# A change to a kernel

A Trainium2 kernel in raw Bass. Each change is traced through the code before it is run; then its result is given, and at the end why.

## The inputs

From the reference program:

~~~python
D_MODEL = 2048
BATCH = 1
SEQ = 256
DEPTH = 1
D_MIX = D_MODEL
D_DIFF = D_MIX // 2
D_HGRN = D_MIX - D_DIFF
DIFF_HEAD_DIM = 128
DIFF_QK_DIM = DIFF_HEAD_DIM // 2
N_DIFF_HEADS = D_DIFF // DIFF_HEAD_DIM
HGRN_HEAD_DIM = 128
N_HGRN_HEADS = D_HGRN // HGRN_HEAD_DIM
HGRN_CHUNK = 64
Q_BLOCK = 128
NUM_BUCKETS = 32
MAX_DISTANCE = 128
N_EXPERTS = 16
N_GROUPS = 4
EXPERTS_PER_GROUP = N_EXPERTS // N_GROUPS
TOP_K = 2
D_EXPERT = D_MODEL // 4
N_MOD = 6
EPS = 1e-6
IN_COLS = 3 * D_DIFF + 4 * D_HGRN
SPLITS = [D_DIFF, 2 * D_DIFF, 3 * D_DIFF, 3 * D_DIFF + D_HGRN, 3 * D_DIFF + 2 * D_HGRN, 3 * D_DIFF + 3 * D_HGRN]
kernel_name = "hybrid_diffattn_hgrn2_groupedmoe_adaln"
_drawn_inputs = setup_inputs
def setup_inputs(seed: int = 0) -> dict:
    key = jax.random.key(seed)
    ks = jax.random.split(key, 24)
    f32 = jnp.float32
    nrm = lambda k, shape, s: jax.random.normal(k, shape, f32) * s
    return {
        "x": nrm(ks[0], (BATCH, SEQ, D_MODEL), 1.0),
        "c": nrm(ks[1], (BATCH, D_MODEL), 1.0),
        "w_in": nrm(ks[2], (DEPTH, D_MODEL, IN_COLS), D_MODEL ** -0.5),
        "w_out": nrm(ks[3], (DEPTH, D_MIX, D_MODEL), D_MIX ** -0.5),
        "attn_norm": 1.0 + nrm(ks[4], (DEPTH, D_MODEL), 0.02),
        "ffn_norm": 1.0 + nrm(ks[5], (DEPTH, D_MODEL), 0.02),
        "w_ada": nrm(ks[6], (DEPTH, D_MODEL, N_MOD * D_MODEL), 0.2 * D_MODEL ** -0.5),
        "b_ada": nrm(ks[7], (DEPTH, N_MOD * D_MODEL), 0.02),
        "lambda_q1": nrm(ks[8], (DEPTH, DIFF_QK_DIM), 0.1),
        "lambda_k1": nrm(ks[9], (DEPTH, DIFF_QK_DIM), 0.1),
        "lambda_q2": nrm(ks[10], (DEPTH, DIFF_QK_DIM), 0.1),
        "lambda_k2": nrm(ks[11], (DEPTH, DIFF_QK_DIM), 0.1),
        "diff_subln": 1.0 + nrm(ks[12], (DEPTH, DIFF_HEAD_DIM), 0.02),
        "hgrn_lb": 1.0 + nrm(ks[13], (DEPTH, D_HGRN), 0.1),
        "hgrn_norm": 1.0 + nrm(ks[14], (DEPTH, HGRN_HEAD_DIM), 0.02),
        "rel_bias": nrm(ks[15], (NUM_BUCKETS, 2 * N_DIFF_HEADS), 0.5),
        "w_router": nrm(ks[16], (D_MODEL, N_EXPERTS), D_MODEL ** -0.5),
        "b_router": nrm(ks[17], (N_EXPERTS,), 0.01),
        "w_gate": nrm(ks[18], (DEPTH, N_EXPERTS, D_MODEL, D_EXPERT), D_MODEL ** -0.5),
        "w_up": nrm(ks[19], (DEPTH, N_EXPERTS, D_MODEL, D_EXPERT), D_MODEL ** -0.5),
        "w_down": nrm(ks[20], (DEPTH, N_EXPERTS, D_EXPERT, D_MODEL), D_EXPERT ** -0.5),
        "final_norm": 1.0 + nrm(ks[21], (D_MODEL,), 0.02),
    }
def setup_inputs(seed=0):
    import zlib
    import numpy as np
    out = dict(_drawn_inputs(seed))
    spreads = {}
    factors = {'attn_norm': 8.0,
     'ffn_norm': 4.635,
     'lambda_q1': 5.792,
     'lambda_k1': 8.0,
     'lambda_q2': 8.0,
     'lambda_k2': 3.996,
     'diff_subln': 8.0,
     'hgrn_norm': 8.0,
     'b_router': 8.0,
     'final_norm': 2.761}
    for name, (base, spread) in spreads.items():
        noise = np.random.default_rng([zlib.crc32(name.encode()), seed]).standard_normal(out[name].shape)
        drawn = base * np.exp(spread * noise) if base else spread * noise
        out[name] = __import__('jax').numpy.asarray(drawn.astype(out[name].dtype))
    for name, factor in factors.items():
        out[name] = (out[name] * factor).astype(out[name].dtype)
    return out
~~~

## The kernel

This version passes the check below. Parts that the changes do not touch are left out, as marked.

~~~python
import math
from contextlib import ExitStack
import numpy as np
import concourse.bass as bass
from concourse import mybir
F32 = mybir.dt.float32
I32 = mybir.dt.int32
U8 = mybir.dt.uint8
ALU = mybir.AluOpType
ACT = mybir.ActivationFunctionType
AX = mybir.AxisListType.X
P = 128
# ... lines 13 to 15 left out
KT = D // P
PANEL = 512
# ... lines 18 to 21 left out
NH = D_DIFF // HD
GH = PANEL // HD
NG = NH // GH
# ... lines 25 to 41 left out
BIAS_W = 3 * P
COL_QD, COL_KD, COL_VD = 0, D_DIFF, 2 * D_DIFF
# ... lines 44 to 50 stand in the diff
    ident = np.eye(P, dtype=np.float32)
    before = (n[:, None] < n[None, :]).astype(np.float32)
    slot = np.broadcast_to(np.tile(np.arange(CAP), 2)[None, :], (P, P)).astype(np.float32)
    rank = np.broadcast_to(np.concatenate([NE - np.arange(NE), NGRP - np.arange(NGRP)])[None, :], (P, NE + NGRP))
    consts = np.concatenate([ident, before, slot, rank.astype(np.float32)], axis=1)
    masks = []
    for half in LEVELS:
# ... lines 58 to 81 left out
    def link(self, ins):
        self.step(ins)
        self.wait()
    def enter(self, i, per):
        self.before, self.per, self.outer = self.n, per, self.turns
# ... lines 87 to 91 left out
def build_program(nc, x, c, w_in, w_out, attn_norm, ffn_norm, w_ada, b_ada, lambda_q1, lambda_k1, lambda_q2,
                  lambda_k2, diff_subln, hgrn_lb, hgrn_norm, rel_bias, w_router, b_router, w_gate, w_up, w_down,
                  final_norm, consts, masks, onehot, out):
    with ExitStack() as ctx:
        def sb(name, shape, dt=F32):
            return ctx.enter_context(nc.sbuf_tensor(name, shape, dt))
        def sem(name):
            return ctx.enter_context(nc.semaphore(name))
        SLOT = 8 * PANEL
        ring = sb("ring", [P, 6, SLOT])
        res = sb("res", [P, NT, D])
        hT = sb("hT", [P, KT, SEQ])
        mixT = sb("mixT", [P, KT, SEQ])
        gates_bc = sb("gates_bc", [P, 2 * D])
        work = sb("work", [P, 7168])
        cst = sb("cst", [P, 3 * P + NE + NGRP])
# ... lines 108 to 115 stand in the diff
        cols = sb("cols", [P, N_ROWS])
        bcols = sb("bcols", [P, 64])
        mod = sb("mod", [P, 64])
        a_mul = sb("a_mul", [P, 2 * KT])
        lb = sb("lb", [P, 5, NH])
        lam = sb("lam", [1, 4, QK])
        lams = sb("lams", [1, 8])
        stat = sb("stat", [P, 64])
# ... lines 124 to 126 left out
        waiter = sb("waiter", [1, 2 * len(LEVELS)])
        ident = cst[:, 0:P]
        before = cst[:, P:2 * P]
# ... lines 130 to 138 left out
        panelv = lambda s: ring[:, s, :].rearrange("p (k n) -> p k n", n=PANEL)
        dbuf = [work[:, 0:1024], work[:, 1024:2048]]
        zbuf = [work[:, 2048:3072], work[:, 3072:4096]]
        sc_diag = work[:, 4096:5120]
        sc_off = work[:, 5120:5632]
        ohb = work[:, 5632:6656]
        sbuf = work[:, 0:1536].rearrange("p (b s n) -> p b s n", b=2, s=2)
        bias = work[:, 1536:3072].rearrange("p (b s n) -> p b s n", b=2, s=2)
        aT = work[:, 3072:4608].rearrange("p (h n) -> p h n", h=GH)
        odb = work[:, 4608:5632]
# ... lines 149 to 155 stand in the diff
        xe = work[:, 0:2048].rearrange("p (k s) -> p k s", k=KT)
        ys = work[:, 2048:4096]
        sel = work[:, 4096:4352].rearrange("p (m s) -> p m s", m=NT)
        selg = work[:, 4352:4608].rearrange("p (m s) -> p m s", m=NT)
        selT = work[:, 4608:4864]
        hid = work[:, 4864:5376]
        hidT = work[:, 5376:5888].rearrange("p (f s) -> p f s", f=FT)
# ... lines 163 to 184 left out
        bank = [ctx.enter_context(nc.psum_tensor(f"bank{b}", [P, PANEL], F32)) for b in range(8)]
        pw = bank[0:4]
        acc, aux = bank[4], bank[5]
# ... lines 188 to 192 left out
        full = [sem(f"slot{s}_full") for s in range(4)]
        free = {s: sem(f"slot{s}_free") for s in (0, 2)}
        efull = [sem(f"expert_slot{s}_full") for s in range(6)]
        efree = [sem(f"expert_slot{s}_free") for s in range(6)]
        ada_a, ada_b = sem("ada_panel_a_done"), sem("ada_panel_b_done")
        ada_copied = sem("ada_row_copied")
        aux_full, aux_read = sem("aux_full"), sem("aux_read")
# ... lines 200 to 202 left out
        cact_ready = sem("cact_ready")
        lam_ready = sem("lambda_ready")
        brow_ready, brow_saved = sem("bias_row_ready"), sem("bias_row_saved")
# ... lines 206 to 239 left out
        c_dve, c_pool, c_rounds = sem("vector_steps"), sem("gpsimd_steps"), sem("vector_round_steps")
        block = ctx.enter_context(nc.Block())
        ADA0 = 4
        WIN_G, WIN_A = 3 * GH + NT, 2 * GH + NT
        WIN_ALL = NG * (WIN_G + WIN_A)
        AUX_G = 8
        AUX_A = AUX_G + 6 * NG
        AUX_O = AUX_A + 9 * NG
        HX_G = [11, 10]
# ... lines 249 to 252 left out
        GIVEN = 1
# ... lines 254 to 256 left out
        def _(sp):
# ... lines 258 to 261 left out
            def load(w, s, half, col, row=None):
                sp.dma_start(panelv(s), w_rows(w, (half if row is None else row) * 8 * P, col)).then_inc(full[s], 16)
            with sp.Fori(0, ADA0) as i:
                for pair, done in ((0, ada_a), (1, ada_b)):
                    col = (2 * i + pair) * PANEL
                    sp.wait_ge(free[2 * pair], GIVEN + i)
                    load(w_ada, 2 * pair, 0, col)
                    sp.wait_ge(done, GIVEN + i)
                    load(w_ada, 2 * pair + 1, 1, col)
            sp.wait_ge(ada_b, GIVEN + ADA0)
            with sp.Fori(0, NG) as i:
                for t, (wcol, nbanks) in enumerate(((COL_FH, 0), (COL_QH, GH), (COL_GH, 2 * GH), (COL_IH, 3 * GH))):
                    n = 4 * i + t
                    acol = 3 * D + n * PANEL
                    sp.wait_ge(free[0], GIVEN + ADA0 + n)
                    load(w_ada, 0, 0, acol)
                    sp.wait_ge(ada_a, GIVEN + ADA0 + n)
                    load(w_ada, 1, 1, acol)
                    sp.wait_ge(free[2], GIVEN + ADA0 + n)
# ... lines 281 to 283 left out
            with sp.Fori(0, NG) as j:
                for t, (wcol, nbanks) in enumerate(((COL_QD, 0), (COL_KD, GH), (COL_VD, 2 * GH))):
                    n = ADA0 + 4 * NG + 3 * j + t
                    acol = (8 + 3 * j) * PANEL if t == 0 else (8 + t + 11 * j) * PANEL
                    sp.wait_ge(free[0], GIVEN + n)
                    load(w_ada, 0, 0, acol)
                    sp.wait_ge(ada_a, GIVEN + n)
                    load(w_ada, 1, 1, acol)
                    sp.wait_ge(free[2], GIVEN + n)
                    load(w_in, 2, 0, wcol + j * PANEL)
                    sp.wait_ge(win_done, GIVEN + WIN_G * NG + WIN_A * j + nbanks)
                    load(w_in, 3, 1, wcol + j * PANEL)
            n = ADA0 + 4 * NG + 3 * NG
            for t in range(2):
                acol = (22 + t) * PANEL
                sp.wait_ge(free[0], GIVEN + n + t)
                load(w_ada, 0, 0, acol)
                sp.wait_ge(ada_a, GIVEN + n + t)
                load(w_ada, 1, 1, acol)
                sp.wait_ge(free[2], GIVEN + n + t)
# ... lines 304 to 309 left out
            sp.wait_ge(free[0], GIVEN + n + 2)
            load(w_out, 0, 1, 2 * PANEL)
            sp.wait_ge(ada_a, GIVEN + n + 2)
            load(w_out, 1, 0, 2 * PANEL)
            sp.wait_ge(free[2], GIVEN + n + 2)
# ... lines 315 to 317 left out
            def expert_loads(n, e, first):
# ... lines 319 to 329 left out
                for k, (w, q, s, released, value) in enumerate(plan):
# ... lines 331 to 336 left out
                    if first:
                        if k == 0:
                            sp.wait_ge(free[0], GIVEN + n_slot0)
                        if k == 1:
                            sp.wait_ge(wout_done, 3 * NT)
                        if k == 2:
                            sp.wait_ge(free[2], GIVEN + n_slot0)
                        if k == 3:
                            sp.wait_ge(wout_done, 4 * NT)
                        if k == 4:
                            sp.wait_ge(diff_out, GIVEN + NG)
# ... lines 348 to 369 left out
        def _(pool):
# ... lines 371 to 374 left out
            pool.tensor_tensor(stat[:, 2:4], stat[:, 2:4], half.to_broadcast([P, NT]), ALU.pow).then_inc(rstd_ready, 1)
            pool.wait_ge(brow_ready, 1)
            pool.dma_start(bias_rows.ap(), work[0:2 * NH, 6656:6656 + BIAS_W]).then_inc(brow_saved, 16)
            with pool.Fori(0, NG) as i:
                ch.enter(i, 1)
                pool.wait_ge(b_ready, i + 1)
                for lv, n in enumerate(LEVELS[1:] + [P]):
                    dt = dbuf[lv % 2]
                    if lv >= 2:
                        pool.wait_ge(z_ready, 8 * i + lv - 1)
# ... lines 385 to 403 left out
            pool.wait_ge(brow_saved, 16)
            pool.wait_ge(hgrn_out, GIVEN + NG)
# ... lines 406 to 413 left out
            for k in range(2, 4):
                pool.wait_ge(var_ready, k)
                pool.tensor_tensor(stat[:, 2:4], stat[:, 2:4], half.to_broadcast([P, NT]), ALU.pow).then_inc(rstd_ready, 1)
        @block.tensor
        def _(pe):
            def mm(o, lhsT, rhs, start=True, stop=True):
                return pe.matmul(o, lhsT, rhs, start=start, stop=stop)
            pe.wait_ge(s_small, 16 * 17)
            pe.wait_ge(s_const, 1)
            pe.transpose(aux[:, 0:N_ROWS], rows[:, :], ident[0:N_ROWS, 0:N_ROWS]).then_inc(pre_t, 1)
            pe.transpose(acc[:, 0:64], brows[:, :], ident[0:64, 0:64]).then_inc(pre_t, 1)
            mm(hx[1][0:2 * NH, 0:BIAS_W], relb[:, :], work[0:BUCKETS + 1, 6656 - BIAS_W:6656]).then_inc(pre_t, 1)
            pe.wait_ge(lam_ready, 1)
            mm(hx[0][:, 0:1], ones[0:1, :], lams[0:1, 4:5]).then_inc(pre_t, 1)
# ... lines 428 to 436 left out
            pe.wait_ge(cact_ready, 1)
            pe.wait_ge(pre_v, 6)
            pe.wait_ge(brow_ready, 1)
            def ada(n, s, filled, done):
                pe.wait_ge(ada_copied, GIVEN + n)
                for half in range(2):
                    pe.wait_ge(full[s + half], filled)
                    for k in range(8):
                        q = k % 4
# ... lines 446 to 461 stand in the diff
                    wp = panelv(2 + half)
                    order = [(k, b) for k in range(8) for b in range(GH)] if half == 0 else \
                            [(k, b) for b in range(GH) for k in range(8)]
                    for at, (k, b) in enumerate(order):
                        if half == 0 and k == 0:
                            pe.wait_ge(win_read, GIVEN + banks[b])
                        ins = mm(pw[b][:, 0:SEQ], wp[:, k, b * P:(b + 1) * P], hT[:, 8 * half + k, :],
                                 start=half == 0 and k == 0, stop=half == 1 and k == 7)
                        if half and k == 7:
                            ins.then_inc(win_done, 1)
                        elif half == 0 and at == len(order) - 1:
                            ins.then_inc(free[2], 1)
                        if at % 8 == 7 and hooks:
                            hooks.pop(0)()
                for hook in hooks:
                    hook()
            def project(filled, banks, hooks):
                for half in range(2):
                    pe.wait_ge(full[2 + half], filled)
# ... lines 481 to 483 left out
                    for at, (k, m) in enumerate(order):
# ... lines 485 to 490 left out
                        elif half == 0 and at == len(order) - 1:
                            ins.then_inc(free[2], 1)
# ... lines 493 to 496 left out
            def norm_sums(outs, use, square):
                for q in range(2):
                    for b in range(2):
                        pe.wait_ge(hx_read[b], GIVEN + outs[b] + q + 1)
                    pe.wait_ge(aux_read, GIVEN + use + q)
                    for h in range(2):
# ... lines 503 to 512 stand in the diff
                if lv == 0:
                    pe.wait_ge(win_read, GIVEN + WIN_G * i + 2 * GH)
                else:
                    pe.wait_ge(z_ready, 8 * i + lv)
                for b in range(2):
                    pe.wait_ge(hx_read[b], GIVEN + HX_G[b] * i + lv)
                    for h in range(2):
                        for m in range(NT):
                            at = (2 * b + h) * SEQ + m * P
                            o = hx[b][:, h * SEQ + m * P:h * SEQ + (m + 1) * P]
                            ins = mm(o, (kh if lv == 0 else z)[:, at:at + P], (qh if lv == 0 else z)[:, at:at + P])
                    ins.then_inc(hx_full[b], 1)
            def level_across(i):
                z = zbuf[1]
                pe.wait_ge(z_ready, 8 * i + 8)
                pe.wait_ge(hx_read[0], GIVEN + HX_G[0] * i + 8)
                for h in range(GH):
                    ins = mm(hx[0][:, h * P:(h + 1) * P], z[:, h * SEQ:h * SEQ + P], z[:, h * SEQ + P:(h + 1) * SEQ])
                ins.then_inc(hx_full[0], 1)
            with pe.Fori(0, NG) as i:
# ... lines 533 to 549 stand in the diff
                    pe.wait_ge(hx_read[b], GIVEN + HX_G[b] * i + 9 - b + h // 2)
                    o = hx[b]
                    vv = toks(vh)[:, :, h * HD:(h + 1) * HD]
# ... lines 553 to 559 stand in the diff
                for s in range(2):
                    r = slice(s * QK, (s + 1) * QK)
                    q, k = heads(qd)[r, h, :], heads(kd)[r, h, :]
                    mm(hx[s][:, 0:SEQ], q[:, P:SEQ], k)
                    mm(hx[s][:, SEQ:SEQ + P], q[:, 0:P], k[:, 0:P]).then_inc(hx_full[s], 1)
            def probs_T(j, h, use):
                pe.wait_ge(a_ready, GH * j + h + 1)
                pe.wait_ge(aux_read, GIVEN + use)
                for at, col in ((0, 2 * P), (P, 0), (2 * P, P)):
                    ins = pe.transpose(aux[:, at:at + P], amix[:, col:col + P], ident)
                ins.then_inc(aux_full, 1)
            with pe.Fori(0, NG) as j:
# ... lines 572 to 598 stand in the diff
                    mm(o[:, 0:P], vv[:, 0, :], aT[:, h, 0:P])
                    mm(o[:, P:SEQ], vv[:, 0, :], aT[:, h, P:2 * P], stop=False)
                    mm(o[:, P:SEQ], vv[:, 1, :], aT[:, h, 2 * P:3 * P], start=False).then_inc(hx_full[b], 1)
                norm_sums([hx_base[b] + HX_A * j + 4 for b in range(2)], a0 + 7, osq_d)
            def out_project(n, s, filled, read):
                pe.wait_ge(win_read, GIVEN + WIN_ALL)
                pe.wait_ge(wout_read, read)
                for half in range(2):
                    pe.wait_ge(full[s + half], filled)
                    if half:
                        pe.wait_ge(diff_out, GIVEN + NG)
                    else:
                        pe.wait_ge(hgrn_out, GIVEN + NG)
# ... lines 612 to 614 left out
                    for at, (k, m) in enumerate(order):
                        kk = k if half else 8 + k
                        ins = mm(pw[2 * (n % 2) + m][:, :], mixT[:, kk, m * P:(m + 1) * P], wp[:, k, :],
                                 start=half == 0 and k == 0, stop=half == 1 and k == 7)
                        if half and k == 7:
                            ins.then_inc(wout_done, 1)
                        elif half == 0 and at == len(order) - 1:
# ... lines 622 to 631 stand in the diff
            pe.wait_ge(aux_read, GIVEN + AUX_O + 2)
            pe.wait_ge(wout_read, 8)
            for q in range(KT // 2):
                for k in range(2):
                    for m in range(NT):
                        ins = pe.transpose(bank[q][:, k * SEQ + m * P:k * SEQ + (m + 1) * P],
                                           xn2[:, m, (2 * q + k) * P:(2 * q + k + 1) * P], ident)
# ... lines 639 to 654 left out
            mm(bank[2][:, 2 * NE:3 * NE], ones[:, :], chosen[:, 1, :], start=False).then_inc(rt_pe, 1)
            def experts(n, r):
# ... lines 657 to 671 left out
                for o, slots, fills, done in ((acc, (0, 1, 2, 3), (1, 1, 1, 1), gate_done), (aux, (4, 5, 0, 1), (1, 1, 2, 2), up_done)):
                    pe.wait_ge(hid_ready, GIVEN + n)
                    for q, (s, f) in enumerate(zip(slots, fills)):
# ... lines 675 to 682 left out
                        ins.then_inc(done if q == 3 else efree[s], 1)
# ... lines 684 to 704 left out
                for m in range(NT):
                    for dc in range(NP_D):
                        if m:
                            pe.wait_ge(sc_read, GIVEN + 8 * n + dc + 1)
                        mm(pw[dc][:, :], selT[:, m * P:(m + 1) * P], ys[:, dc * PANEL:(dc + 1) * PANEL]).then_inc(sc_done, 1)
# ... lines 710 to 718 left out
        def _(act):
# ... lines 720 to 739 left out
            for m in range(NT):
                act.activation(xn[:, m, :], res[:, m, :], ACT.Square, accum_out=stat[:, m:m + 1]).then_inc(sumsq, 1)
            act.wait_ge(pre_t, 1)
            act.activation(cols[:, :], aux[:, 0:N_ROWS], ACT.Copy).then_inc(pre_v, 1)
            act.wait_ge(pre_v, 1)
            act.activation(stat[:, 24:24 + KT], cols[:, ROW_C:ROW_C + KT], ACT.Exp, scale=-1.0).then_inc(pre_v, 1)
            act.wait_ge(pre_t, 2)
            act.activation(bcols[:, :], acc[:, 0:64], ACT.Copy).then_inc(pre_v, 1)
            act.wait_ge(pre_t, 3)
            act.activation(work[0:2 * NH, 6656:6656 + BIAS_W], hx[1][0:2 * NH, 0:BIAS_W], ACT.Copy).then_inc(brow_ready, 1)
# ... lines 750 to 754 left out
            act.activation(stat[:, 4:5], hx[0][:, 0:1], ACT.Copy, scale=-1.0).then_inc(pre_v, 1)
            for q in range(0, KT // 2, 2):
                act.wait_ge(xt_full, q + 1)
# ... lines 758 to 764 stand in the diff
            backwards = lambda t: t.rearrange("p (c n) -> p c n", n=P)[:, :, ::-1]
            def copy_banks(w0, dst):
                for b in range(GH):
                    act.wait_ge(win_done, GIVEN + w0 + b + 1)
                    act.activation(dst[:, b * SEQ:(b + 1) * SEQ], pw[b][:, 0:SEQ], ACT.Copy).then_inc(win_read, 1)
            def copy_queries(w0, dst):
                for b in range(GH):
                    act.wait_ge(win_done, GIVEN + w0 + b + 1)
                    act.activation(dst[:, b * SEQ:(b + 1) * SEQ].rearrange("p (c n) -> p c n", n=P),
                                   backwards(pw[b][:, 0:SEQ]), ACT.Copy, scale=float(QK) ** -0.5).then_inc(win_read, 1)
            def copy_values(w0, dst):
                for m in range(NT):
                    act.wait_ge(win_done, GIVEN + w0 + m + 1)
                    act.activation(toks(dst)[:, m, :], pw[m][:, :], ACT.Copy).then_inc(win_read, 1)
            def head_outputs(used, dst, square):
                for h in range(GH):
                    b = h % 2
                    act.wait_ge(hx_full[b], used[b] + h // 2 + 1)
                    at = slice(h * SEQ, (h + 1) * SEQ)
                    act.activation(dst[:, at], hx[b][:, 0:SEQ], ACT.Copy)
                    act.activation(square[:, at], hx[b][:, 0:SEQ], ACT.Square).then_inc(hx_read[b], 1)
            def rstd(read, n, src, dst):
                act.wait_ge(aux_read, GIVEN + read)
                act.activation(dst, src, ACT.Ln).then_inc(or_log, 1)
                act.wait_ge(or_log, n + 1)
# ... lines 790 to 808 stand in the diff
                    if n < CHUNK:
                        act.activation(d, d, ACT.Exp).then_inc(e_ready, 1)
                    elif n == CHUNK:
# ... lines 812 to 814 left out
                    else:
                        d4, b4 = (t.rearrange("p (h c n) -> p h c n", c=4, n=CHUNK) for t in (d, bh))
                        act.activation(d4[:, :, 0:2, :], d4[:, :, 0:2, :], ACT.Exp)
# ... lines 818 to 841 stand in the diff
                        for q, (at, n) in enumerate(((0, SEQ), (SEQ, P))):
                            v = sbuf[:, h % 2, s, at:at + n]
# ... lines 844 to 858 stand in the diff
                n, m = q // NT, q % NT
                act.wait_ge(res_ready, q + 1)
                act.activation(work[:, q * PANEL:(q + 1) * PANEL], res[:, m, n * PANEL:(n + 1) * PANEL], ACT.Square,
                               accum_out=stat[:, 52 + m * NP_D + n:53 + m * NP_D + n]).then_inc(sumsq, 1)
# ... lines 863 to 871 left out
            act.activation(lt, bank[0][0:NE, 0:SEQ], ACT.Copy).then_inc(rt_act, 1)
            act.wait_ge(rt_dve, 1)
            act.activation(prob, prob, ACT.Exp).then_inc(rt_act, 1)
            def experts(n):
# ... lines 876 to 883 left out
                act.activation(selT, hx[0][:, 0:SEQ], ACT.Copy).then_inc(m_read[0], 1)
# ... lines 885 to 887 left out
                act.activation(hidT[:, :, :], hx[1][:, :].rearrange("p (f s) -> p f s", f=FT), ACT.Copy).then_inc(m_read[1], 1)
                for dc in range(2):
                    act.wait_ge(y_done, 4 * n + dc + 1)
                    act.activation(ys[:, dc * PANEL:(dc + 1) * PANEL], pw[dc][:, :], ACT.Copy).then_inc(y_act, 1)
# ... lines 892 to 900 left out
            for m in range(NT):
                act.activation(xn2[:, m, :], res[:, m, :], ACT.Square, accum_out=stat[:, m:m + 1]).then_inc(sumsq, 1)
        @block.vector
        def _(dve):
            ch = Chain(dve, c_dve)
            tt, ts, stt = dve.tensor_tensor, dve.tensor_scalar, dve.scalar_tensor_tensor
# ... lines 907 to 917 left out
            ts(stat[:, 2:4], stat[:, 0:2], 1.0 / D, EPS, ALU.mult, ALU.add).then_inc(var_ready, 1)
            dve.wait_ge(s_small, 16 * 17)
            dve.tensor_copy(msk[:, :, :].rearrange("p l n -> p (l n)"), work[:, 0:len(LEVELS) * P]).then_inc(mask_ready, 1)
# ... lines 921 to 923 left out
            for m in range(NT):
                ts(xn[:, m, :], res[:, m, :], stat[:, 2 + m:3 + m], None, ALU.mult).then_inc(xn_ready, 1)
            dve.wait_ge(pre_v, 1)
            lbc = cols[:, ROW_LB:ROW_LB + NH]
            tt(lb[:, 0, :], lbc, lbc, ALU.subtract).then_inc(pre_d, 1)
# ... lines 929 to 935 stand in the diff
            ch.link(dve.reciprocal(lb[:, 2, :], lb[:, 1, :]))
            ch.link(tt(lb[:, 3, :], lb[:, 1, :], lb[:, 2, :], ALU.mult))
            ch.link(tt(lb[:, 4, :], lb[:, 3, :], lb[:, 3, :], ALU.subtract))
            ch.link(ts(lb[:, 4, :], lb[:, 4, :], 0.0, None, ALU.max))
            ch.step(ts(lb[:, 0, :], lb[:, 4, :], -1.0, 1.0, ALU.mult, ALU.add))
            ch.link(ts(cols[:, ROW_SUB:ROW_SUB + 1], cols[:, ROW_SUB:ROW_SUB + 1], 1.0 - LAMBDA_INIT, None, ALU.mult))
            for q in range(1, KT // 2, 2):
                dve.wait_ge(xt_full, q + 1)
# ... lines 944 to 951 stand in the diff
            dve.wait_ge(aux_read, GIVEN + AUX_G)
            dve.wait_ge(pre_v, 3)
            ch.link(tt(mod[:, 0:2 * KT], mod[:, 0:2 * KT], bcols[:, 0:2 * KT], ALU.add))
            ch.link(stt(a_mul[:, 0:KT], mod[:, KT:2 * KT], 1.0, cols[:, ROW_AN:ROW_AN + KT], ALU.add, ALU.mult))
            dve.wait_ge(xt_a, KT // 4)
            dve.wait_ge(xt_v, KT // 4)
# ... lines 958 to 970 stand in the diff
                    ch.link(dve.reciprocal(zbuf[n], zbuf[n]))
                for h in range(GH):
                    hd = i * GH + h
                    at = slice(h * SEQ, (h + 1) * SEQ)
                    ts(kh[:, at], zbuf[1][:, at], lb[:, 0, bass.ds(hd, 1)], None, ALU.mult)
                    ch.step(ts(dbuf[0][:, at], zbuf[0][:, at], lb[:, 0, bass.ds(hd, 1)], lb[:, 4, bass.ds(hd, 1)], ALU.mult, ALU.add))
# ... lines 977 to 989 stand in the diff
                    tt(z4[:, :, 0, :], k4[:, :, 0, :], d4[:, :, 0, :], ALU.mult)
                    tt(z4[:, :, 1, :], q4[:, :, 1, :], d4[:, :, 1, :], ALU.mult).then_inc(z_ready, 1)
                def keep(level):
                    for b in range(2):
                        dve.wait_ge(hx_full[b], HX_G[b] * i + level + 1)
                        dst = sc_diag[:, b * 4 * P:(b + 1) * 4 * P].rearrange("p (q n) -> p q n", n=P)
                        ch.step(dve.memset(waiter[:, 2 * level + b:2 * level + b + 1], 0.0))
                        own = msk[:, level:level + 1, :].to_broadcast([P, 4, P])
                        dve.copy_predicated(dst, own, hx[b][:, :].rearrange("p (q n) -> p q n", n=P)).then_inc(hx_read[b], 1)
                halves = LEVELS[1:] + [P]
                dve.wait_ge(mask_ready, 1)
# ... lines 1001 to 1012 stand in the diff
                ts(ohb, gh, -CLAMP, None, ALU.max).then_inc(g_clamped, 1)
                dve.wait_ge(g_exp, i + 1)
# ... lines 1015 to 1024 stand in the diff
                ch.link(tt(ohb, ohb, dbuf[1], ALU.mult))
                tt(mixT[:, bass.ds(NH + GH * i, GH), :].rearrange("p h t -> p (h t)"), ohb, gh, ALU.mult).then_inc(hgrn_out, 1)
                ch.leave(NG)
            dve.wait_ge(s_bload, 32)
            def add_gate(use, col):
                dve.wait_ge(aux_full, use + 1)
                g = gates_bc[:, bass.ds(col, PANEL)]
                tt(g, aux[:, :], g, ALU.add).then_inc(aux_read, 1)
# ... lines 1033 to 1040 stand in the diff
                    for s in range(2):
                        dve.wait_ge(hx_full[s], hx_base[s] + HX_A * j + h + 1)
                        tt(sbuf[:, b, s, :], hx[s][:, 0:3 * P], bias[:, b, s, :], ALU.add).then_inc(hx_read[s], 1)
                    for s in range(2):
                        dve.wait_ge(hx_read[s], GIVEN + hx_base[s] + HX_A * j + h + 1)
# ... lines 1046 to 1056 stand in the diff
                    for q, (at, n) in enumerate(((0, SEQ), (SEQ, P))):
# ... lines 1058 to 1064 stand in the diff
                dve.wait_ge(or_ready, NG + j + 1)
                for b in range(2):
                    dve.wait_ge(hx_read[b], GIVEN + hx_base[b] + HX_A * (j + 1))
                stt(mixT[:, bass.ds(GH * j, GH), :].rearrange("p h t -> p (h t)"), odb, cols[:, ROW_SUB:ROW_SUB + 1],
                    rs_d, ALU.mult, ALU.mult).then_inc(diff_out, 1)
# ... lines 1070 to 1075 stand in the diff
                dve.wait_ge(wout_done, q + 1)
                if q:
                    dve.wait_ge(res_ready, q)
                tt(tmp, pw[2 * (n % 2) + m][:, :], gates_bc[:, at], ALU.mult).then_inc(wout_read, 1)
                dve.wait_ge(wout_read, q + 1)
                tt(res[:, m, at], res[:, m, at], tmp, ALU.add).then_inc(res_ready, 1)
# ... lines 1082 to 1085 left out
            ts(stat[:, 2:4], stat[:, 0:2], 1.0 / D, EPS, ALU.mult, ALU.add).then_inc(var_ready, 1)
            dve.wait_ge(rstd_ready, 2)
            dve.wait_ge(res_ready, NT * NP_D)
            for m in range(NT):
                ts(xn2[:, m, :], res[:, m, :], stat[:, 2 + m:3 + m], None, ALU.mult).then_inc(xn_ready, 1)
# ... lines 1091 to 1147 left out
            dve.tensor_copy(count_i[0:1, 0:1], stat[0:1, 5:6]).then_inc(routed, 1)
# ... lines 1149 to 1156 left out
            def experts(n, e, ch):
# ... lines 1158 to 1165 left out
                ts(hid, acc[:, :], -CLAMP, None, ALU.max).then_inc(gate_clamped, 1)
# ... lines 1167 to 1171 left out
                tt(hid, aux[:, :], hid, ALU.mult).then_inc(hid_ready, 1)
                dve.wait_ge(m_full[0], 3 * n + 3)
                select(e + 2)
                for dc in range(2, NP_D):
                    dve.wait_ge(y_done, 4 * n + dc + 1)
                    dve.tensor_copy(ys[:, dc * PANEL:(dc + 1) * PANEL], pw[dc][:, :]).then_inc(y_dve, 1)
                for q in range(NT * NP_D):
# ... lines 1179 to 1182 left out
                    tt(ytmp, pw[dc][:, :], gates_bc[:, D + dc * PANEL:D + (dc + 1) * PANEL], ALU.mult).then_inc(sc_read, 1)
# ... lines 1184 to 1205 left out
            dve.nop().then_inc(moe_out, 1)
            dve.wait_ge(sumsq, 2 * NT + NT * NP_D)
            ts(stat[:, 2:4], stat[:, 0:2], 1.0 / D, EPS, ALU.mult, ALU.add).then_inc(var_ready, 1)
            dve.wait_ge(rstd_ready, 3)
            dve.wait_ge(fn_loaded, 16)
            for m in range(NT):
                stt(res[:, m, :], res[:, m, :], stat[:, 2 + m:3 + m], fnorm, ALU.mult, ALU.mult).then_inc(out_ready, 1)
# ... lines 1213 to 1232 left out
~~~

## The check

Each version is built for the chip and then run in the instruction-level simulator with its race detector on. The run must end, and the outputs must be finite and agree with the reference within bounds. A version can fail by a data race, a semaphore race, a deadlock, NaN or inf, wrong values, a read of memory that it has not written, or a refusal by the build. The simulator fills memory that was never written with NaN and refuses most reads of bytes that still belong to an earlier tile.

## Change 1, to the kernel above

~~~diff
--- before.py
+++ after.py
@@ -44,7 +44,7 @@
 COL_QH = 3 * D_DIFF
 COL_FH, COL_IH, COL_GH = COL_QH + D_HGRN, COL_QH + 2 * D_HGRN, COL_QH + 3 * D_HGRN
 LEVELS = [0, 32, 16, 8, 4, 2, 1, 64]
-PER_HGRN, PER_DIFF, PER_EXPERTS = 28, 24, 11
+PER_HGRN, PER_DIFF, PER_EXPERTS = 28 + 4 * 14, 24 + 3 * 14, 11
 ROW_C, ROW_AN, ROW_FN, ROW_LB, ROW_SUB, ROW_HN, N_ROWS = 0, 16, 32, 48, 56, 57, 58
 def shape_constants():
     n = np.arange(P)
@@ -108,8 +108,8 @@
         msk = sb("msk", [P, len(LEVELS), P], U8)
         ones = sb("ones", [P, P])
         mean_w = sb("mean_w", [P, P])
+        ccol = sb("ccol", [P, KT])
         cact = sb("cact", [P, KT, 32])
-        arow = sb("arow", [P, PANEL])
         resets = sb("resets", [P, SEQ])
         rows = sb("rows", [N_ROWS, P])
         brows = sb("brows", [64, P])
@@ -149,7 +149,8 @@
         amix = work[:, 5632:6016]
         osq_d = work[:, 0:1024]
         rs_d = work[:, 5632:6656]
-        tmp = work[:, 6656:7168]
+        tmp = work[:, 4608:5120]
+        arow = [sb("arow", [P, PANEL])[:, :], work[:, 6656:7168]]
         xn = mixT[:, :, :].rearrange("p k t -> p (k t)").rearrange("p (m n) -> p m n", m=NT)
         xn2 = hT[:, :, :].rearrange("p k t -> p (k t)").rearrange("p (m n) -> p m n", m=NT)
         h2T = mixT
@@ -446,16 +447,14 @@
                         ins = mm(acc[32 * q:32 * q + 32, :], cact[:, 8 * half + k, :], panelv(s + half)[:, k, :],
                                  start=half == 0 and k < 4, stop=half == 1 and k >= 4)
                     ins.then_inc(done if half else free[s], 1)
-            def ada_columns(n, use):
-                pe.wait_ge(ada_copied, GIVEN + n + 1)
+            def ada_columns(row, use):
                 pe.wait_ge(aux_read, GIVEN + use)
                 for q in range(4):
-                    ins = pe.transpose(aux[:, q * P:(q + 1) * P], arow[:, q * P:(q + 1) * P], ident)
+                    ins = pe.transpose(aux[:, q * P:(q + 1) * P], arow[row][:, q * P:(q + 1) * P], ident)
                 ins.then_inc(aux_full, 1)
-            def ada_spread(n, use):
-                pe.wait_ge(ada_copied, GIVEN + n + 1)
+            def ada_spread(row, use):
                 pe.wait_ge(aux_read, GIVEN + use)
-                mm(aux[:, :], ones[:, :], arow[:, :]).then_inc(aux_full, 1)
+                mm(aux[:, :], ones[:, :], arow[row]).then_inc(aux_full, 1)
             def project_T(filled, banks, hooks):
                 for half in range(2):
                     pe.wait_ge(full[2 + half], filled)
@@ -503,10 +502,10 @@
                         ins = mm(aux[:, h * SEQ:(h + 1) * SEQ], mean_w[:, :], square[:, (2 * q + h) * SEQ:(2 * q + h + 1) * SEQ])
                     ins.then_inc(aux_full, 1)
             with pe.Fori(0, ADA0) as i:
-                ada(2 * i, 0, 16 * i + 16, ada_a)
-                ada_columns(2 * i, 2 * i)
-                ada(2 * i + 1, 2, 16 * i + 16, ada_b)
-                ada_columns(2 * i + 1, 2 * i + 1)
+                for t, (s, done) in enumerate(((0, ada_a), (2, ada_b))):
+                    ada(2 * i + t, s, 16 * i + 16, done)
+                    pe.wait_ge(ada_copied, GIVEN + 2 * i + t + 1)
+                    ada_columns(0, 2 * i + t)
             pe.wait_ge(h_ready, 1)
             def level(i, lv):
                 z = zbuf[(lv - 1) % 2]
@@ -533,17 +532,22 @@
                 w0 = WIN_G * i
                 panels = [[w0] * 4, [w0 + b + 1 for b in range(4)], [w0 + GH + b + 1 for b in range(4)],
                           [w0 + 2 * GH + b + 1 for b in range(NT)]]
+                u0 = AUX_G + 6 * i
+                def turn_ada(t, use):
+                    pe.wait_ge(ada_a, GIVEN + ADA0 + 4 * i + t + 1)
+                    ada_columns(t % 2, use)
                 for t in range(4):
-                    n = 2 * ADA0 + 4 * i + t
                     filled = 16 * (ADA0 + 4 * i + t + 1)
-                    ada(n, 0, filled, ada_a)
-                    if t < 2:
+                    if t == 0:
                         project_T(filled, panels[t], [])
+                    elif t == 1:
+                        project_T(filled, panels[t], [lambda t=t: turn_ada(t, u0 + t) for t in range(2)])
                     elif t == 2:
-                        project_T(filled, panels[t], [lambda lv=lv: level(i, lv) for lv in range(8)])
+                        hooks = [lambda lv=lv: level(i, lv) for lv in range(8)]
+                        hooks[0] = lambda: (turn_ada(2, u0 + 2), level(i, 0))
+                        project_T(filled, panels[t], hooks)
                     else:
                         project(filled, panels[t], [lambda: level_across(i)])
-                    ada_columns(n, AUX_G + 6 * i + t)
                 pe.wait_ge(win_read, GIVEN + WIN_G * i + WIN_G)
                 for h in range(GH):
                     b = h % 2
@@ -553,7 +557,8 @@
                     mm(o[:, 0:P], vv[:, 0, :], sc_diag[:, h * SEQ:h * SEQ + P])
                     mm(o[:, P:SEQ], vv[:, 0, :], sc_off[:, h * P:(h + 1) * P], stop=False)
                     mm(o[:, P:SEQ], vv[:, 1, :], sc_diag[:, h * SEQ + P:(h + 1) * SEQ], start=False).then_inc(hx_full[b], 1)
-                norm_sums([HX_G[b] * i + 9 - b for b in range(2)], AUX_G + 6 * i + 4, zbuf[0])
+                norm_sums([HX_G[b] * i + 9 - b for b in range(2)], u0 + 3, zbuf[0])
+                turn_ada(3, u0 + 5)
             def scores(j, h):
                 for s in range(2):
                     pe.wait_ge(hx_read[s], GIVEN + hx_base[s] + HX_A * j + h)
@@ -572,27 +577,28 @@
                 w0 = WIN_G * NG + WIN_A * j
                 a0 = AUX_A + 9 * j
                 panels = [[w0] * 4, [w0 + b + 1 for b in range(4)], [w0 + GH + b + 1 for b in range(NT)]]
+                def turn_ada(t, use):
+                    pe.wait_ge(ada_a, GIVEN + ADA0 + 4 * NG + 3 * j + t + 1)
+                    ada_spread(t % 2, use)
                 for t in range(3):
-                    n = 2 * ADA0 + 4 * NG + 3 * j + t
                     filled = 16 * (ADA0 + 4 * NG + 3 * j + t + 1)
-                    ada(n, 0, filled, ada_a)
-                    if t < 2:
+                    if t == 0:
                         project_T(filled, panels[t], [])
-                        ada_spread(n, a0 + t)
+                    elif t == 1:
+                        project_T(filled, panels[t], [lambda t=t: turn_ada(t, a0 + t) for t in range(2)])
                     else:
                         nop = lambda: None
                         pe.wait_ge(win_read, GIVEN + w0 + 2 * GH)
                         scores(j, 0)
                         project(filled, panels[t], [
-                            nop, nop, lambda: (probs_T(j, 0, a0 + 2), scores(j, 1)), nop,
-                            lambda: (probs_T(j, 1, a0 + 3), scores(j, 2)), nop,
-                            lambda: (probs_T(j, 2, a0 + 4), scores(j, 3))])
-                        ada_spread(n, a0 + 5)
+                            lambda: turn_ada(2, a0 + 2), nop, lambda: (probs_T(j, 0, a0 + 3), scores(j, 1)), nop,
+                            lambda: (probs_T(j, 1, a0 + 4), scores(j, 2)), nop,
+                            lambda: (probs_T(j, 2, a0 + 5), scores(j, 3))])
                         probs_T(j, 3, a0 + 6)
                 pe.wait_ge(win_read, GIVEN + w0 + WIN_A)
                 for h in range(GH):
                     b = h % 2
-                    pe.wait_ge(aux_read, GIVEN + a0 + (3 + h if h < 3 else 7))
+                    pe.wait_ge(aux_read, GIVEN + a0 + 4 + h)
                     pe.wait_ge(hx_read[b], GIVEN + hx_base[b] + HX_A * j + 4 + h // 2)
                     vv = toks(vd)[:, :, h * HD:(h + 1) * HD]
                     o = hx[b]
@@ -622,10 +628,9 @@
                             ins.then_inc(free[s], 1)
             used = ADA0 + 7 * NG
             for t in range(2):
-                n = 2 * ADA0 + 7 * NG + t
-                ada(n, 0, 16 * (used + t + 1), ada_a)
                 out_project(t, 2, 16 * (used + t + 1), 0)
-                ada_spread(n, AUX_O + t)
+                pe.wait_ge(ada_a, GIVEN + used + t + 1)
+                ada_spread(t, AUX_O + t)
             out_project(2, 0, 16 * (used + 3), 2)
             out_project(3, 2, 16 * (used + 3), 4)
             pe.wait_ge(xn_ready, 2 * NT)
@@ -758,7 +763,7 @@
                 act.activation(hT[:, 2 * q:2 * q + 2, :].rearrange("p k t -> p (k t)"), pw[q % 4][:, :], ACT.Copy).then_inc(xt_a, 1)
             def copy_row(done, value):
                 act.wait_ge(done, GIVEN + value)
-                act.activation(arow[:, :], acc[:, :], ACT.Copy).then_inc(ada_copied, 1)
+                act.activation(arow[0], acc[:, :], ACT.Copy).then_inc(ada_copied, 1)
             with act.Fori(0, ADA0) as i:
                 copy_row(ada_a, i + 1)
                 copy_row(ada_b, i + 1)
@@ -790,19 +795,15 @@
                 act.activation(dst, dst, ACT.Exp, scale=-0.5).then_inc(or_ready, 1)
             with act.Fori(0, NG) as i:
                 w0 = WIN_G * i
-                ada_n = ADA0 + 4 * i
-                copy_row(ada_a, ada_n + 1)
                 act.wait_ge(hgrn_out, GIVEN + i)
                 copy_banks(w0, dbuf[0])
                 act.wait_ge(f_clamped, i + 1)
                 act.activation(zbuf[0], dbuf[1], ACT.Exp, scale=-1.0).then_inc(f_exp, 1)
                 act.activation(zbuf[1], dbuf[1], ACT.Exp).then_inc(f_exp, 1)
-                copy_row(ada_a, ada_n + 2)
                 act.wait_ge(f_split, i + 1)
                 act.activation(zbuf[0], dbuf[1], ACT.Ln).then_inc(f_log, 1)
                 act.activation(zbuf[1], dbuf[0], ACT.Ln, scale=1.0 / SPLIT).then_inc(f_log, 1)
                 copy_banks(w0 + GH, qh)
-                copy_row(ada_a, ada_n + 3)
                 for lv, n in enumerate(LEVELS[1:] + [P]):
                     act.wait_ge(d_ready, 8 * i + lv + 1)
                     d = dbuf[lv % 2]
@@ -818,24 +819,19 @@
                         act.activation(d4[:, :, 3, :], d4[:, :, 3, :], ACT.Exp)
                         act.activation(d4[:, :, 2, :], b4[:, :, 2, :], ACT.Exp).then_inc(e_ready, 1)
                 copy_banks(w0 + 2 * GH, gh)
-                copy_row(ada_a, ada_n + 4)
                 act.wait_ge(g_clamped, i + 1)
                 act.activation(ohb, ohb, ACT.Exp, scale=-1.0).then_inc(g_exp, 1)
                 copy_values(w0 + 3 * GH, vh)
                 act.wait_ge(g_done, i + 1)
                 head_outputs([HX_G[b] * i + 9 - b for b in range(2)], ohb, zbuf[0])
-                rstd(AUX_G + 6 * i + 6, i, dbuf[0], dbuf[1])
+                rstd(AUX_G + 6 * i + 5, i, dbuf[0], dbuf[1])
             act.wait_ge(hgrn_out, GIVEN + NG)
             with act.Fori(0, NG) as j:
                 w0 = WIN_G * NG + WIN_A * j
                 a0 = AUX_A + 9 * j
-                ada_n = ADA0 + 4 * NG + 3 * j
-                copy_row(ada_a, ada_n + 1)
                 act.wait_ge(diff_out, GIVEN + j)
                 copy_queries(w0, qd)
-                copy_row(ada_a, ada_n + 2)
                 copy_banks(w0 + GH, kd)
-                copy_row(ada_a, ada_n + 3)
                 for h in range(GH):
                     act.wait_ge(max_ready, GH * j + h + 1)
                     for s in range(2):
@@ -844,15 +840,13 @@
                             ins = act.activation(v, v, ACT.Exp, bias=stat[:, 44 + 2 * q + s:45 + 2 * q + s],
                                                  accum_out=stat[:, 48 + 2 * q + s:49 + 2 * q + s])
                     ins.then_inc(p_ready, 1)
-                    act.wait_ge(aux_full, a0 + (3 + h if h < 3 else 7))
+                    act.wait_ge(aux_full, a0 + 4 + h)
                     act.activation(aT[:, h, :].rearrange("p (c n) -> p c n", n=P), backwards(aux[:, 0:3 * P]),
                                    ACT.Copy).then_inc(aux_read, 1)
                 copy_values(w0 + 2 * GH, vd)
                 act.wait_ge(a_ready, GH * j + GH)
                 head_outputs([hx_base[b] + HX_A * j + 4 for b in range(2)], odb, osq_d)
                 rstd(a0 + 9, NG + j, rs_d, rs_d)
-            for t in range(2):
-                copy_row(ada_a, ADA0 + 7 * NG + t + 1)
             act.wait_ge(diff_out, GIVEN + NG)
             act.dma_start(wr, w_router.rearrange("(k p) e -> p k e", p=P)).then_inc(wr_loaded, 16)
             for q in range(NT * NP_D):
@@ -929,7 +923,8 @@
             dve.wait_ge(pre_v, 2)
             ch.link(ts(stat[:, 24:24 + KT], stat[:, 24:24 + KT], 1.0, None, ALU.add))
             ch.link(dve.reciprocal(stat[:, 24:24 + KT], stat[:, 24:24 + KT]))
-            tt(cact[:, :, 0], stat[:, 24:24 + KT], cols[:, ROW_C:ROW_C + KT], ALU.mult).then_inc(cact_ready, 1)
+            ch.link(tt(ccol[:, :], stat[:, 24:24 + KT], cols[:, ROW_C:ROW_C + KT], ALU.mult))
+            dve.tensor_copy(cact[:, :, 0], ccol[:, :]).then_inc(cact_ready, 1)
             dve.wait_ge(pre_v, 4)
             stt(lams[0:1, 4:5], lams[0:1, 2:3], LAMBDA_INIT, lams[0:1, 3:4], ALU.add, ALU.subtract).then_inc(lam_ready, 1)
             dve.wait_ge(pre_v, 5)
@@ -944,8 +939,25 @@
                 dve.tensor_copy(hT[:, 2 * q:2 * q + 2, :].rearrange("p k t -> p (k t)"), pw[q % 4][:, :]).then_inc(xt_v, 1)
             def sum_columns(use, col):
                 dve.wait_ge(aux_full, use + 1)
-                part = aux[:, :].rearrange("p (q g r) -> p q g r", q=4, r=32)[:, :, :, 0]
+                part = aux[:, :].rearrange("p (q n) -> p q n", q=4)
                 dve.reduce_sum(mod[:, bass.ds(col, 4)], part, axis=AX).then_inc(aux_read, 1)
+            def sum_panel(n, row, posted):
+                dve.wait_ge(aux_full, posted)
+                for half in range(2):
+                    dve.wait_ge(full[half], 16 * (n + 1))
+                    for k in range(8):
+                        kk = 8 * half + k
+                        if kk == 0:
+                            ins = ts(arow[row], panelv(half)[:, k, :], ccol[:, kk:kk + 1], None, ALU.mult)
+                        else:
+                            ins = stt(arow[row], panelv(half)[:, k, :], ccol[:, kk:kk + 1], arow[row], ALU.mult, ALU.add)
+                        if k < 7:
+                            ch.link(ins)
+                        elif half == 0:
+                            ins.then_inc(free[0], 1)
+                            dve.wait_ge(free[0], GIVEN + n + 1)
+                        else:
+                            ins.then_inc(ada_a, 1)
             with dve.Fori(0, ADA0) as i:
                 for t in range(2):
                     sum_columns(2 * i + t, 8 * i + 4 * t)
@@ -958,13 +970,17 @@
             for k in range(KT):
                 ins = ts(hT[:, k, :], hT[:, k, :], a_mul[:, k:k + 1], mod[:, k:k + 1], ALU.mult, ALU.add)
             ins.then_inc(h_ready, 1)
+            dve.wait_ge(brow_saved, 16)
             with dve.Fori(0, NG) as i:
                 ch.enter(i, PER_HGRN)
                 w0 = WIN_G * i
                 u0 = AUX_G + 6 * i
-                sum_columns(u0, 2 * KT + 16 * i)
+                n0 = ADA0 + 4 * i
+                sum_panel(n0, 0, u0 - 1)
+                sum_panel(n0 + 1, 1, u0)
                 dve.wait_ge(win_read, GIVEN + w0 + GH)
                 ts(dbuf[1], dbuf[0], -CLAMP, CLAMP, ALU.max, ALU.min).then_inc(f_clamped, 1)
+                sum_columns(u0, 2 * KT + 16 * i)
                 for n in range(2):
                     dve.wait_ge(f_exp, 2 * i + n + 1)
                     ch.link(ts(zbuf[n], zbuf[n], 1.0, None, ALU.add))
@@ -977,13 +993,14 @@
                 ch.wait()
                 ts(dbuf[1], dbuf[0], SPLIT, None, ALU.max)
                 ts(dbuf[0], dbuf[0], TINY, SPLIT, ALU.max, ALU.min).then_inc(f_split, 1)
+                sum_columns(u0 + 1, 2 * KT + 16 * i + 4)
                 dve.wait_ge(f_log, 2 * i + 2)
                 ch.link(tt(dbuf[0], zbuf[0], zbuf[1], ALU.add))
                 for h in range(GH):
                     at = slice(h * SEQ, (h + 1) * SEQ)
                     ins = dve.tensor_tensor_scan(bh[:, at], resets[:, :], dbuf[0][:, at], 0.0, ALU.mult, ALU.add)
                 ins.then_inc(b_ready, 1)
-                sum_columns(u0 + 1, 2 * KT + 16 * i + 4)
+                sum_panel(n0 + 2, 0, u0 + 1)
                 def decay(lv, n):
                     dve.wait_ge(e_ready, 8 * i + lv + 1)
                     z4, d4, k4, q4 = (t.rearrange("p (q s n) -> p q s n", s=2, n=n) for t in (zbuf[lv % 2], dbuf[lv % 2], kh, qh))
@@ -1001,12 +1018,12 @@
                 dve.wait_ge(win_read, GIVEN + w0 + 2 * GH)
                 decay(0, halves[0])
                 decay(1, halves[1])
+                sum_columns(u0 + 2, 2 * KT + 16 * i + 8)
                 keep(0)
                 for level in range(1, 8):
                     keep(level)
                     if level + 1 < 8:
                         decay(level + 1, halves[level + 1])
-                sum_columns(u0 + 2, 2 * KT + 16 * i + 8)
                 dve.wait_ge(hx_full[0], HX_G[0] * i + 9)
                 dve.tensor_copy(sc_off, hx[0][:, :]).then_inc(hx_read[0], 1)
                 dve.wait_ge(win_read, GIVEN + w0 + 3 * GH)
@@ -1015,10 +1032,11 @@
                 ch.link(ts(ohb, ohb, 1.0, None, ALU.add))
                 ch.link(dve.reciprocal(ohb, ohb))
                 stt(gh, gh, cols[:, ROW_HN:ROW_HN + 1], ohb, ALU.mult, ALU.mult).then_inc(g_done, 1)
-                sum_columns(u0 + 3, 2 * KT + 16 * i + 12)
+                sum_panel(n0 + 3, 1, u0 + 2)
                 for q in range(2):
-                    dve.wait_ge(aux_full, u0 + 5 + q)
+                    dve.wait_ge(aux_full, u0 + 4 + q)
                     ts(dbuf[0][:, q * PANEL:(q + 1) * PANEL], aux[:, :], EPS, None, ALU.add).then_inc(aux_read, 1)
+                sum_columns(u0 + 5, 2 * KT + 16 * i + 12)
                 dve.wait_ge(or_ready, i + 1)
                 for b in range(2):
                     dve.wait_ge(hx_read[b], GIVEN + HX_G[b] * (i + 1))
@@ -1033,8 +1051,12 @@
             with dve.Fori(0, NG) as j:
                 ch.enter(j, PER_DIFF)
                 a0 = AUX_A + 9 * j
+                n0 = ADA0 + 4 * NG + 3 * j
+                sum_panel(n0, 0, a0)
+                sum_panel(n0 + 1, 1, a0)
                 add_gate(a0, 3 * j * PANEL)
                 add_gate(a0 + 1, (3 * j + 1) * PANEL)
+                sum_panel(n0 + 2, 0, a0 + 1)
                 for h in range(GH):
                     b = h % 2
                     dve.wait_ge(bias_loaded[b], 64 * j + 32 * (h // 2 + 1))
@@ -1046,11 +1068,13 @@
                     ch.step(dve.reduce_max(stat[:, 44:46], sbuf[:, b, :, 0:SEQ], axis=AX))
                     ch.link(dve.reduce_max(stat[:, 46:48], sbuf[:, b, :, SEQ:3 * P], axis=AX))
                     ts(stat[:, 44:48], stat[:, 44:48], -1.0, None, ALU.mult).then_inc(max_ready, 1)
+                    if h == 0:
+                        add_gate(a0 + 2, (3 * j + 2) * PANEL)
                     dve.wait_ge(p_ready, GH * j + h + 1)
                     ch.link(dve.reciprocal(stat[:, 48:52], stat[:, 48:52]))
                     ch.link(ts(stat[:, 49:52:2], stat[:, 49:52:2], stat[:, 4:5], None, ALU.mult))
                     if h:
-                        dve.wait_ge(aux_full, a0 + 2 + h)
+                        dve.wait_ge(aux_full, a0 + 3 + h)
                     for q, (at, n) in enumerate(((0, SEQ), (SEQ, P))):
                         ch.step(ts(amix[:, at:at + n], sbuf[:, b, 1, at:at + n], stat[:, 49 + 2 * q:50 + 2 * q], None, ALU.mult))
                     ch.wait()
@@ -1058,7 +1082,6 @@
                         ins = stt(amix[:, at:at + n], sbuf[:, b, 0, at:at + n], stat[:, 48 + 2 * q:49 + 2 * q],
                                   amix[:, at:at + n], ALU.mult, ALU.add)
                     ins.then_inc(a_ready, 1)
-                add_gate(a0 + 5, (3 * j + 2) * PANEL)
                 for q in range(2):
                     dve.wait_ge(aux_full, a0 + 8 + q)
                     ts(rs_d[:, q * PANEL:(q + 1) * PANEL], aux[:, :], EPS, None, ALU.add).then_inc(aux_read, 1)
@@ -1070,6 +1093,8 @@
                 ch.leave(NG)
             ch.link(tt(mod[:, 2 * KT:4 * KT], mod[:, 2 * KT:4 * KT], bcols[:, 2 * KT:4 * KT], ALU.add))
             ch.link(stt(a_mul[:, KT:2 * KT], mod[:, 3 * KT:4 * KT], 1.0, cols[:, ROW_FN:ROW_FN + KT], ALU.add, ALU.mult))
+            for t in range(2):
+                sum_panel(ADA0 + 7 * NG + t, t, AUX_O)
             for q in range(NT * NP_D):
                 n, m = q // NT, q % NT
                 at = slice(n * PANEL, (n + 1) * PANEL)
~~~

### Trace

1. Hunks in order.
 - `PER_HGRN`, `PER_DIFF` grow by 4*14 and 3*14.
 - `ccol` is added and `arow` leaves its place in the list.
 - `tmp` moves to work 4608:5120. `arow` becomes a pair: an SBUF tensor and work 6656:7168.
 - PE: `ada_columns` and `ada_spread` take a row and lose their `ada_copied` wait. The prologue keeps that wait. In the loops `ada(...)` goes, `turn_ada` waits on `ada_a`, and `aux` uses are renumbered.
 - ACT: `copy_row` remains only in the prologue; `aux_full` and `rstd` numbers move.
 - DVE: `ccol` is computed, `sum_columns` sums 128 columns, `sum_panel` is new, and `brow_saved` is awaited.

2. Chain counts. `sum_panel` links when `k < 7`: seven per half, 14 per panel. HGRN calls it four times (56), diff three times (42). Both constants match. The final two calls and the `ccol` link stand outside the loops, where no per-round constant applies.

3. Does each in-place sum see its previous step? The Trainium skill's VectorE page says that a same-engine read-after-write needs a semaphore. Steps k=0..6 use `ch.link`, which waits. Step 7 of half 0 does `then_inc(free[0], 1)` and then `wait_ge(free[0], GIVEN + n + 1)`. First trip n=4: PE made four increments in the prologue, DVE makes the fifth, and the wait is GIVEN+5. Last n=19 waits for GIVEN+20. Step 7 of half 1 increments `ada_a`, and the next panel never reads that row before PE has. Closed.

4. Ring slots. DVE waits `full[half] >= 16*(n+1)`: 80 for n=4. SP reloads slot 0 only after `free[0]`, and slot 1 only after `ada_a`; both increments sit on the last reader, with earlier readers linked. Can PE's and DVE's increments of `free[0]` mix? DVE's fifth follows the slot-0 load, which SP issued after PE's fourth. After n=19, PE increments it again only in `out_project(2, 0, ...)`, after a later fill. Ordered.

5. Can a row be overwritten before PE has read it? HGRN uses are u0 (row 0), u0+1 (row 1), u0+2 (row 0), norm sums u0+3 and u0+4, then u0+5 (row 1).
 - i=0, u0=8: DVE has already read uses 0..7, so `aux_full >= 8`.
 - i=1, u0=14: row 0 waits 13, and its last reader, use 10, posted 11. Row 1 waits 14, the post of use 13.
 - Inside a round n0+2 waits u0+1, the post of use u0; n0+3 waits u0+2, the post of use u0+1.
 - Diff: `AUX_A`=20. j=0 waits 20, covering use 19. j=1 has a0=29 and waits 29. n0+2 waits a0+1.
 - End: `AUX_O`=38; both panels wait 38, and rows 0 and 1 differ. Closed.

6. Bytes of row 1, work 6656:7168. The bias row lies at 6656:7040 and a DMA reads it; `dve.wait_ge(brow_saved, 16)` precedes the loop. HGRN views end at 6656 (`ohb` 5632:6656), and so do the diff views (`rs_d`). The `onehot` region ends at 6656. Row 0's ACT writes are ordered through PE's transposes and `aux_full`.

7. `tmp` at 4608:5120 lies in `odb`. The last `odb` reader is DVE's own `stt`, signalled by `diff_out`, with several linked instructions and the two panels between. `aT` ends at 4608 and the Square scratch ends at 4096. `wr` is loaded at this time, and its location is in left-out lines; nothing printed places it here.

8. Deadlock in HGRN. SP issues slots 0,1 of a turn before waiting for that turn's `free[2]`, so n0+1 needs only turn 0's slot 3, whose `win_done` value is from the previous round. DVE's two leading panels therefore finish. PE turn 0 needs only w_in. In turn 1, hook 0 waits `ada_a` and posts u0; hook 1 needs `aux_read` from `sum_columns(u0)`. That follows `f_clamped`, which needs turn 0's copies only. `sum_columns(u0 + 1)` needs hook 1, and hook 1 needs nothing later from DVE. n0+2's slots follow turn 1's slot 3, which needs turn 0's `win_done`. Turn 2's first hook posts u0+2 before `level(i, 0)`, while DVE runs both decays on `e_ready`, then reads it before `keep(0)`. The eight levels still fit eight hook points (32 matmuls per half).

9. Tail of HGRN: `norm_sums(..., u0 + 3)` posts u0+4 and u0+5, and DVE waits `u0 + 4 + q`. Turn 3 then posts u0+6, read by `sum_columns(u0 + 5)`. `rstd` waits u0+5 reads, which covers both norm halves. n0+3 needs SP turn 3, gated by turn 1's `win_done`. Closed.

10. Diff round, a0=20: gates 20, 21, 22; probabilities 23, 24, 25, 26; norms 27, 28. ACT waits `a0 + 4 + h`: 24..27. DVE waits `a0 + 3 + h`: 24..26, the preceding head's transpose. PE waits reads a0+4+h. Norm posts are a0+8 and a0+9; `rstd` at a0+9 agrees. Does head 0 circle? `scores(j, 0)` comes before `project`, so DVE reaches `add_gate(a0 + 2)`; the first hook posts it without needing `a_ready`. The probability hook follows. No cycle.

11. End: the SP loads for n=18,19 need no `wout_done` in the printed part, and both sums precede DVE's q loop. PE spreads after each of the first two out_project calls in the previous order. The `add_gate` calls for `AUX_O` are in left-out lines, but their PE sequence is unchanged.

12. Values. `panelv` row k,p with half*8*P pairs with `ccol[:, 8*half+k]`, the same value `cact[:, 8*half+k, 0]` holds. A transpose followed by the 128-wide sum gives the partition sum. In the prologue only rows 32q carry data; the other `cact` columns had to be zero already for the ones-matmul spread. The reduce shape [P,4,128] gives [P,4]. Column maps (gates 8,9,10,11,20,21,22,23) are unchanged.

13. Do removed waits expose anything? ACT's writes of `qh`, `qd`, `kd` still wait on the current round's `win_done`, an increment on PE matmuls later than the old readers; the skill's TensorE page states that matmuls complete in program order. `zbuf[0]` is covered by the `aux_read` in `rstd`. The experts' `acc` writes come long after PE's own `ada_copied` waits.

14. Operands: fp32 SBUF with [P,1] scalars, all starting at partition 0; legal for VectorE. Growth is 64 bytes per partition.

15. Weighing: the riskiest access is DVE's rewrite of `arow[1]` against PE's read and the bias-row DMA; the `posted` waits and `brow_saved` close it. The residual doubt is `tmp` against unseen views. The forecast is a pass.

Verdict before the run: it passes the check (chance of passing: 83 in 100).

### Result

The version passed the check.

## Why change 1 passed

A near version failed with a data race:

~~~text
RaceCondition: Single-core race (core 0)
WRITE(work) without proper synchronization with prior op READ(work) that updates bias_row_saved to 16, but this WRITE only waited on bias_row_saved >= 0. The prior op is SDMA packets on SWDGE queue 0 (qPoolDynamic) engines 0,1,2,3,4,5,6,7,8,9,10,11,12,13,14,15 (#0 on engine 0).
Prior Instruction I-621 :  PL DMACopy wait:S[bias_row_ready]>=1 out=[dt.float32@bias_rows_set:[[384, 16], [1, 384]]] in=[dt.float32@work_set+6656:[[7168, 16], [1, 384]]] queue=qPoolDynamic mode=Copy oob_is_err=True cce_op=AluOpType.bypass single_packet=False ant_dge_precooked=False  update:S[bias_row_saved]+=16
[cut]
~~~

From that version to this one:

~~~diff
--- before.py
+++ after.py
@@ -971,4 +971,5 @@
                 ins = ts(hT[:, k, :], hT[:, k, :], a_mul[:, k:k + 1], mod[:, k:k + 1], ALU.mult, ALU.add)
             ins.then_inc(h_ready, 1)
+            dve.wait_ge(brow_saved, 16)
             with dve.Fori(0, NG) as i:
                 ch.enter(i, PER_HGRN)
~~~

The place most easily broken is the new home of row 1, `work[:, 6656:7168]`. The bias row lies in its first 384 columns, on 16 partitions: Pool issues `pool.dma_start(bias_rows.ap(), work[0:2 * NH, 6656:6656 + BIAS_W])`, which adds 16 to `brow_saved` when done. DVE now writes there in the first HGRN round, through `sum_panel(n0 + 1, 1, u0)`. The one line that differs from the near version, `dve.wait_ge(brow_saved, 16)` before that loop, orders the two.

Without it the message reports a WRITE of `work` that waited only on `bias_row_saved >= 0`, against the DMA's read in I-621. It does not name the writer; the first `arow[1]` product is the likely one. The rule comes from the message, and the DMA skill page agrees: data movement is finished only at the full 16. The `posted` waits on `aux_full` order DVE behind PE, and say nothing of this DMA.

Before the change this region was `tmp`, first written in the output projection. Pool's own `pool.wait_ge(brow_saved, 16)` likely protected it, through the later bias loads on which DVE waits with `bias_loaded`; those loads are left out.

Reuse of both rows is also ordered: at i=1, row 0 waits for `aux_full` 13 and row 1 for 14, after their last readers, uses 10 and 13.

The trace in hindsight. The forecast was right. Step 6 decided it: it set row 1 at 6656:7168 against the bias row at 6656:7040 and named the `brow_saved` wait, the very line whose absence raced in the near version. Steps 2, 3, 4, 5 and 10 recount correctly: 56 and 42 links, 80 and GIVEN+20, waits at 13, 14, 20, 29 and 38, probabilities 23 to 26.

Step 7 (place of `wr`), step 8 (SP's HGRN waits), step 11 (SP loads and the `AUX_O` gates) and step 12 (zero columns of `cact`) rested partly on left-out lines. The pass settles the doubt about `tmp` and unseen views for the simulator only; no chip run is shown.

To carry over. When a scratch buffer moves to bytes that an earlier DMA reads, and its first write comes earlier than that region's former user did, check that the new writer's engine waits, directly or through another engine, for the DMA's full completion count.
